# A change to a kernel

A Trainium2 kernel in raw Bass. Each change is traced through the code before it is run; then its result is given, and at the end why.

## The inputs

From the reference program:

~~~python
D_MODEL = 2048
BATCH = 1
SEQ = 256
DEPTH = 1
DEC_BATCH = 8
DEC_SEQ = 1
PAST_LEN = 2048
PAGE_SIZE = 128
S5_WIDTH = D_MODEL // 2
S5_GROUP = 16
S5_GROUPS = S5_WIDTH // S5_GROUP
S5_STATE = 64
HG_WIDTH = D_MODEL // 2
HG_HEAD_DIM = 128
HG_HEADS = HG_WIDTH // HG_HEAD_DIM
HG_CHUNK = 64
SPLIT_SIZES = (S5_WIDTH, HG_WIDTH, HG_WIDTH, HG_WIDTH, HG_WIDTH, D_MODEL, D_MODEL)
IN_COLS = sum(SPLIT_SIZES)
SPLIT_POINTS = tuple(np.cumsum(SPLIT_SIZES)[:-1].tolist())
N_GROUPS = 4
EXPERTS_PER_GROUP = 8
N_EXPERTS = N_GROUPS * EXPERTS_PER_GROUP
TOP_K = 2
D_EXPERT = 256
PLE_DIM = 256
DEEPNORM_ALPHA = (2 * DEPTH) ** 0.25
DEEPNORM_BETA = (8 * DEPTH) ** -0.25
LN_EPS = 1e-5
RMS_EPS = 1e-6
DT_MIN = 1e-3
DT_MAX = 1e-1
kernel_name = "s5_hgrn2_gated_parallel_hiermoe_decoder_step"
F32 = jnp.float32
~~~

The reference program's inputs, by name, type and shape:

~~~text
x_prompt: float32 [1, 256, 2048]
x_sample: float32 [8, 1, 2048]
p_prompt: float32 [1, 1, 256, 256]
p_sample: float32 [1, 8, 1, 256]
state_s5_re: float32 [1, 8, 64, 64]
state_s5_im: float32 [1, 8, 64, 64]
state_hgrn: float32 [1, 8, 8, 128, 128]
w_in: float32 [1, 2048, 9216]
s5_lambda_re: float32 [1, 64, 64]
s5_lambda_im: float32 [1, 64, 64]
s5_log_dt: float32 [1, 64]
s5_b_re: float32 [1, 64, 64, 16]
s5_b_im: float32 [1, 64, 64, 16]
s5_c_re: float32 [1, 64, 16, 64]
s5_c_im: float32 [1, 64, 16, 64]
s5_d: float32 [1, 1024]
s5_w_glu: float32 [1, 1024, 1024]
hg_lower_bounds: float32 [1, 1024]
hg_norm_gain: float32 [1, 128]
w_branch_a: float32 [1, 1024, 2048]
w_branch_b: float32 [1, 1024, 2048]
w_out: float32 [1, 2048, 2048]
ln1_gain: float32 [1, 2048]
ln1_bias: float32 [1, 2048]
w_group_router: float32 [1, 2048, 4]
b_group_router: float32 [1, 4]
w_expert_router: float32 [1, 2048, 32]
b_expert_router: float32 [1, 32]
w_exp_gate: float32 [1, 32, 2048, 256]
w_exp_up: float32 [1, 32, 2048, 256]
w_exp_down: float32 [1, 32, 256, 2048]
w_ple_proj: float32 [1, 256, 2048]
w_ple_gate: float32 [1, 2048, 2048]
ln2_gain: float32 [1, 2048]
ln2_bias: float32 [1, 2048]
~~~

## The kernel

This version passes the check below. Parts that the changes do not touch are left out, as marked.

~~~python
from contextlib import ExitStack
import numpy as np
import concourse.bass as bass
from concourse import mybir
F32 = mybir.dt.float32
F32R = mybir.dt.float32r
I32 = mybir.dt.int32
U32 = mybir.dt.uint32
ALU = mybir.AluOpType
ACT = mybir.ActivationFunctionType
AX_X = mybir.AxisListType.X
P = 128
D = 2048
KD = D // P
T = 256
NB = 8
NT = T + NB
HALF = 128
W = 1024
KW = W // P
NST = 32
HEADS = 8
HG = 4
GROUPS, EPG, FE = 4, 8, 256
NEXP = GROUPS * EPG
RM = 10
FILLERS = (40, 12)
FIXED = 8
WIDE = 12
PAIRS = [[2 * g, 2 * g + 1] for g in range(NEXP // 2)]
# ... lines 31 to 40 stand in the diff
NORM_ORDER = (2, 0, 1)
LEVELS = [1, 2, 4, 8, 16, 32, 64]
C_ID, C_LT, C_IO, C_MJ, C_MC, C_MB, C_CS = 0, 128, 256, 384, 388, 390, 392
C_RS = 408
C_MASK = C_RS + 512
C_END = C_MASK + 8 * 128
def shape_constants():
    r = np.arange(128)
    c = np.zeros((128, C_END), np.float32)
    c[:, C_ID:C_ID + 128] = np.eye(128)
    c[:, C_LT:C_LT + 128] = r[:, None] < r[None, :]
    c[:, C_IO:C_IO + 128] = r[None, :]
    c[:, C_MJ:C_MJ + 4] = (r[:, None] // 32) == np.arange(4)
    c[:, C_MC:C_MC + 2] = ((r[:, None] // 16) % 2) == np.arange(2)
    c[:, C_MB:C_MB + 2] = (r[:, None] // 64) == np.arange(2)
    for h in range(HG):
        c[:, C_CS + h * HG + h] = 1.0 / 128
        c[h, C_RS + h * 128:C_RS + (h + 1) * 128] = 1.0
    c[:, C_MASK:C_MASK + 128] = np.eye(128)
    for n, w in enumerate(LEVELS):
        s, t = r[:, None], r[None, :]
        c[:, C_MASK + (n + 1) * 128:C_MASK + (n + 2) * 128] = (
            (s // (2 * w) == t // (2 * w)) & (s // w % 2 == 0) & (t // w % 2 == 1))
    return c
RD = 4
RH = 2
BLK_IN, BLK_GLU, BLK_BB, BLK_BA, BLK_O, BLK_END = 0, 18, 20, 24, 28, 32
N_IN, N_GLU, N_BB, N_BA, N_O, N_END = 0, 72, 76, 84, 92, 108
SPLIT_IN = 8
def is_split(n):
# ... lines 71 to 73 left out
def build(nc, t, outs):
    base = (nc.sbuf_base + 63) // 64 * 64
    end = nc.sbuf_usable_end
    R_CONST = base
# ... lines 78 to 81 left out
    R_RAW = R_GAB + 2 * KD * NT * 4
    R_HI = R_RAW + RD * 8192
    R_AR = R_HI + RH * 8192
    assert R_AR + 59520 <= end
    used_const = [R_CONST]
    def at(name, off, shape, dt=F32):
        return nc.alloc_sbuf_tensor_at(name, shape, dt, offset=off)
    def const(name, shape, dt=F32):
        size = 4
        for s in shape[1:]:
            size *= s
        off = used_const[0]
        used_const[0] = off + (size + 31) // 32 * 32
        assert used_const[0] <= R_XT, name
        return at(name, off, shape, dt)
    ident = const("ident", [P, 128])
    lowtri = const("lowtri", [P, 128])
    iota = const("iota", [P, 128])
    ones = const("ones", [P, 128])
    small = const("small", [P, 24])
    maskJ, maskC, maskB = small[:, 0:4], small[:, 4:6], small[:, 6:8]
    colsel = small[:, 8:24].rearrange("p (h m) -> p h m", h=HG)
    rowsel_at = used_const[0]
    rowsel = const("rowsel", [HG, HG, 128])
    masks_at = used_const[0]
    masks = const("masks", [P, 8, 128])
    dskip = const("dskip", [P, KW])
    gnorm = const("gnorm", [P, 1])
    lbraw = const("lbraw", [P, KW])
    lb = const("lb", [P, KW])
# ... lines 112 to 118 stand in the diff
    ab = const("ab", [P, 2, NST])
    mag = const("mag", [P, NST])
    stats = const("stats", [P, 3, 4, 6])
    mv = const("mv", [P, 3, 2])
    rstd = const("rstd", [P, 3])
    nmr = const("nmr", [P, 3])
    XT = at("XT", R_XT, [P, KD, NT])
    U = at("U", R_Z, [P, KW, NT])
    Q = at("Q", R_Z + ZSZ, [P, KW, NT])
    FG = at("FG", R_Z + 2 * ZSZ, [P, KW, NT])
    IV = at("IV", R_Z + 3 * ZSZ, [P, KW, NT])
    G = at("G", R_Z + 4 * ZSZ, [P, KW, NT])
    GA = at("GA", R_GAB, [P, KD, NT])
    GB = at("GB", R_GAB + KD * NT * 4, [P, KD, NT])
    XH = at("XH", R_GAB, [P, KD, NT], F32R)
    XL = at("XL", R_GAB + KD * NT * 4, [P, KD, NT], F32R)
    raw = at("raw", R_RAW, [P, RD, 2048])
    lo = at("lo", R_RAW, [P, RD, 2048], F32R)
    hi = at("hi", R_HI, [P, RH, 2048], F32R)
    xtok = at("xtok", R_AR, [P, 3, D])
    Pr = at("Pr", R_AR, [P, NST, HALF])
    Pi = at("Pi", R_AR + 16384, [P, NST, HALF])
    BBT = at("BBT", R_AR + 32768, [P, 2, KW, 128])
    CT = at("CT", R_AR + 40960, [P, 2, KW, 128])
    wA = at("wA", R_AR + 49152, [P, 2, T])
    wB = at("wB", R_AR + 51200, [P, 2, T])
    ws = at("ws", R_AR + 53248, [P, 2, T])
    xst = at("xst", R_AR + 55296, [P, 2, 2, T])
    o = R_Z + 3 * ZSZ
    braw = at("braw", o, [P, 2, NST, 16])
# ... lines 149 to 184 left out
    YGL = at("YGL", R_AR + ZSZ, [P, KW, NT], F32R)
    YAH = at("YAH", R_AR + 2 * ZSZ, [P, KW, NT], F32R)
    YAL = at("YAL", R_AR + 3 * ZSZ, [P, KW, NT], F32R)
    YBH = at("YBH", R_AR + 4 * ZSZ, [P, KW, NT], F32R)
    YBL = at("YBL", R_AR + 5 * ZSZ, [P, KW, NT], F32R)
    MH = at("MH", R_Z + ZSZ, [P, KD, NT], F32R)
    ML = at("ML", R_Z + 3 * ZSZ, [P, KD, NT], F32R)
    htok = at("htok", R_AR, [P, 3, D])
    wrr = at("wrr", R_AR + 40960, [P, KD, 36])
    rbias = at("rbias", R_AR + 47104, [P, 36])
    pT = at("pT", R_AR + 50272, [P, 2, NT])
    ptok = at("ptok", R_AR + 52416, [P, 3, 256])
    HT = at("HT", R_XT, [P, KD, NT])
    plebuf = at("plebuf", sigtmp_at, [P, 4, NT])
    atok = at("atok", R_Z, [P, 3, D])
    hH = at("hH", R_AR + 24576, [P, 2, KD, 128], F32R)
    hL = at("hL", R_AR, [P, 2, KD, 128], F32R)
    hS = at("hS", R_AR + 52384, [P, KD, 128], F32R)
    assert R_AR + 52384 + 8192 <= end
    selm = at("selm", R_AR + 40960, [P, 2, 2, 256], F32R)
    sels = at("sels", R_AR + 45056, [P, 2, 256], F32R)
    SelT = at("SelT", R_AR + 47104, [P, 2, NT], F32R)
    outh = at("outh", R_AR + 16384, [P, 2, 512], F32R)
    outl = at("outl", R_AR + 20480, [P, 2, 512], F32R)
    Xg = at("Xg", R_Z + 24576, [P, KD, 256])
    mslot = [at(f"mslot{n}", off, [P, 2048]) for n, off in enumerate(
        [R_GAB + 8192 * q for q in range(4)] + [R_RAW + 8192 * q for q in range(4)] + [R_HI, R_HI + 8192])]
    gsil = at("gsil", masks_at, [P, FE])
    hid = at("hid", masks_at + 1024, [P, FE])
    hidT = at("hidT", masks_at + 2048, [P, 2, 128])
# ... lines 215 to 220 stand in the diff
    lnrow = at("lnrow", R_AR + 45568, [KD, 2, 128])
    wsum = at("wsum", R_AR + 46720, [P, 2, 36])
    wall = at("wall", R_AR + 47264, [P, 2, 36])
    diag = at("diag", sigtmp_at, [P, 2, NT])
    spread_ln = at("spread_ln", R_AR + 16384, [P, 2, NT])
    small_at = [rowsel_at]
    def router_small(name, shape, dt=F32):
        size = 4
        for x in shape[1:]:
            size *= x
        off = small_at[0]
        small_at[0] = off + (size + 31) // 32 * 32
        assert small_at[0] <= rowsel_at + 2048, name
        return at(name, off, shape, dt)
    logit = router_small("logit", [P, 3, 36])
    lg8 = router_small("lg8", [P, 3, 8])
    gmx = router_small("gmx", [P, 3, 8])
    gix = router_small("gix", [P, 3, 8], U32)
    gif = router_small("gif", [P, 3, 8])
    ing = router_small("ing", [P, 3, 8])
    emx = router_small("emx", [P, 3, 8])
    eix = router_small("eix", [P, 3, 8], U32)
    eif = router_small("eif", [P, 3, 8])
    gex = router_small("gex", [P, 3, 4])
    rsm = router_small("rsm", [P, 3, 8])
    ctmp = router_small("ctmp", [P, 3, 8])
    mem8 = router_small("mem8", [P, 2, 3, EPG])
    o = R_Z
    beats = at("beats", o, [P, NEXP - FIXED, NEXP - FIXED])
    key = at("key", o + 3200, [P, NEXP])
    place = at("place", o + 3328, [P, NEXP])
    whose = at("whose", o + 3456, [P, NEXP])
    total = at("total", o + 3584, [P, NEXP])
    choice = at("choice", o + 3712, [P, 2, 3, NEXP])
    spot = at("spot", o + 4480, [P, 2, 3, NEXP])
    spotid = at("spotid", o + 5248, [P, 2, 3])
    memn = at("memn", o + 5312, [P, 3, NEXP])
    over = at("over", o + 5696, [P, 6])
    inall = at("inall", o + 5728, [P, 3, NEXP])
    ln1 = const("ln1", [P, 2, KD])
    lnk = const("lnk", [P, 2, KD])
    warm = const("warm", [P, 1])
    oh = const("oh", [P, 3, GROUPS])
    mem = const("mem", [P, 3, NEXP])
    comb = const("comb", [P, 3, NEXP])
    rank = const("rank", [P, 3, NEXP])
    flagf = const("flagf", [P, 2])
    flag = const("flag", [P, 1], I32)
    order = const("order", [P, NEXP], I32)
    with ExitStack() as ctx:
        def sem(name):
            return ctx.enter_context(nc.semaphore(name))
        bank = [ctx.enter_context(nc.psum_tensor(f"bank{n}", [P, 512], F32)) for n in range(8)]
        s_const, s_id, s_vec = sem("const_loaded"), sem("identity_loaded"), sem("vectors_loaded")
# ... lines 275 to 280 stand in the diff
        acc_ready = sem("tile_summed")
        acc_read = [sem(f"bank{m}_read") for m in range(4)]
        sig_ready = sem("sigmoid_ready")
        misc_ready = sem("side_bank_ready")
        misc_read = {b: sem(f"side_bank{b}_read") for b in (4, 5, 6, 7)}
        chain = sem("vector_chain")
        xh_done, xt_done = sem("x_high_done"), sem("x_split_done")
        a_hi, a_lo, a_raw = sem("act_high"), sem("act_low"), sem("act_raw")
        s_ones = sem("ones_set")
        lb_diff, lb_exp = sem("lower_bound_diff"), sem("lower_bound_exp")
        dt_exp, dt_wide = sem("dt_exp"), sem("dt_wide")
        ang_ready, trig_done, abs_done = sem("angle_ready"), sem("trig_done"), sem("abs_done")
        tab_part, tab_done = sem("table_products"), sem("table_sums")
        blk_ready, ublk_ready = sem("block_forms_ready"), sem("sample_u_ready")
        bu_ready, bu_read = sem("bu_ready"), sem("bu_read")
        xt_ready, xt_used = sem("s5_x_ready"), sem("s5_x_used")
        yt_ready, gelu_done = sem("y_ready"), sem("gelu_done")
        outT, st_out = sem("states_transposed"), sem("stores_done")
        h_k, h_q, h_sc, h_scread = sem("hg_k_ready"), sem("hg_level_ready"), sem("hg_scores"), sem("hg_scores_read")
        h_kts, h_blk, h_new = sem("hg_k_decayed"), sem("hg_v_spread"), sem("hg_state_new")
        h_stq = [sem("hg_state_in0"), sem("hg_state_in1")]
        h_sto = [sem("hg_state_out0"), sem("hg_state_out1")]
        h_ms, h_sqrt, h_rstd = sem("hg_ms"), sem("hg_sqrt"), sem("hg_rstd")
        h_fin, h_done = sem("hg_final"), sem("hg_done")
        hpre, stat_done = sem("h_pre_ready"), sem("stats_taken")
        ln_var, ln_sq, ln_nmr = sem("variance"), sem("deviation"), sem("ln_scalars")
        gained = sem("gained")
        norm_act = sem("normalized")
        w_gained, diag_ready = sem("router_weights_scaled"), sem("diagonals_ready")
        ht_mul, ht_done = sem("features_normalized"), sem("features_ready")
# ... lines 311 to 352 left out
        misc = {}
# ... lines 354 to 356 left out
        def block_of(rnd, g):
            for blk, groups in enumerate(BLOCKS[rnd]):
                if g in groups:
                    return blk, groups.index(g), g == groups[-1]
# ... lines 361 to 378 left out
        for rnd, plan in enumerate(PLANS):
            for g, experts in enumerate(plan):
                for s in range(4):
# ... lines 382 to 384 left out
                    if rnd == 0 and g in PLE_AT:
                        ple_places(PLE_AT[g], PLE_SLICE.get(s, ()))
# ... lines 387 to 402 left out
        def side_read(eng, name):
            n, b, use = misc[name]
# ... lines 405 to 416 left out
        def _(pe):
            ring = [4, 5, 6, 7]
            def side(name):
# ... lines 420 to 422 left out
                misc[name] = (len(misc), b, uses[b])
# ... lines 424 to 428 left out
            def mm(out, w, x, start, stop):
                return nc.tensor.matmul(out, w, x, start=start, stop=stop)
# ... lines 431 to 435 left out
            for k in range(KD):
# ... lines 437 to 439 left out
                for tt, (t0, tn) in enumerate(TOK):
                    last = nc.tensor.transpose(b[:, t0:t0 + tn], xtok[0:tn, tt, k * 128:(k + 1) * 128],
                                               ident[0:tn, 0:tn])
# ... lines 443 to 486 left out
            def hgrn(hg, p):
                H0 = hg * HG
                if p == 0:
                    for c in range(2):
                        b = side(("v", hg, c))
                        for hh in range(HG):
                            last = nc.tensor.transpose(b[:, hh * 128:(hh + 1) * 128],
                                                       IV[:, H0 + hh, c * 128:(c + 1) * 128], ident[:, :])
                        last.then_inc(misc_ready, 1)
                    pe.wait_ge(h_k, hg + 1)
                    for name, src, h0 in (("sv", IV, H0), ("sk", kk, 0)):
                        b = side((name, hg))
                        for hh in range(HG):
                            last = nc.tensor.transpose(b[0:NB, hh * 128:(hh + 1) * 128],
                                                       src[:, h0 + hh, T:NT], ident[:, :])
# ... lines 502 to 518 left out
                if p == 8:
                    pe.wait_ge(h_kts, hg + 1)
                    for c in range(2):
                        b = side(("k", hg, c))
                        for hh in range(HG):
                            last = nc.tensor.transpose(b[:, hh * 128:(hh + 1) * 128],
                                                       kt[:, 0, hh, c * 128:(c + 1) * 128], ident[:, :])
# ... lines 526 to 570 left out
            for c in range(N_GLU):
                if c == 1:
                    pe.wait_ge(dt_wide, 1)
                    b = side("par")
                    for i in range(3):
                        last = nc.tensor.transpose(b[:, 32 * i:32 * i + 32], parnat[:, i, :],
                                                   ident[0:32, 0:32])
                    last.then_inc(misc_ready, 1)
                if c == 5 or c == 6:
                    pe.wait_ge(blk_ready, c - 4)
                    for ri in range(2):
                        for half in range(2):
                            b = side((c, ri, half))
                            for q in range(4):
                                k = half * 4 + q
                                last = nc.tensor.transpose(
                                    b[:, q * 128:(q + 1) * 128],
                                    yblk[:, ri].rearrange("p t c -> p (t c)")[:, k * 128:(k + 1) * 128],
                                    ident[:, :])
                            last.then_inc(misc_ready, 1)
                if c == 7:
                    b = side("s")
                    for q in range(4):
                        last = nc.tensor.transpose(b[:, q * 128:(q + 1) * 128], snat[:, q // 2, q % 2, :],
                                                   ident[:, :])
# ... lines 596 to 619 left out
                if c == S5_END:
# ... lines 621 to 624 left out
                    for ri in range(2):
                        last = nc.tensor.transpose(b[0:NST, ri * 128:(ri + 1) * 128], fin[:, ri, :],
                                                   ident[:, :])
                    last.then_inc(misc_ready, 1)
                    b = side("xso")
                    for q in range(4):
                        last = nc.tensor.transpose(b[:, q * 128:(q + 1) * 128],
                                                   xs[:, q // 2, (q % 2) * 128:(q % 2 + 1) * 128], ident[:, :])
# ... lines 633 to 665 left out
            for k in range(2):
                for tt, (t0, tn) in enumerate(TOK):
                    last = nc.tensor.transpose(b2[k][:, t0:t0 + tn], ptok[0:tn, tt, k * 128:(k + 1) * 128],
                                               ident[0:tn, 0:tn])
# ... lines 670 to 672 left out
            for i in range(2):
                last = nc.tensor.transpose(b[:, i * KD:(i + 1) * KD], lnrow[:, i, :], ident[0:KD, 0:KD])
# ... lines 675 to 685 left out
            def to_tokens(name, src, ready):
                def go(j):
                    pe.wait_ge(ready, j + 1)
                    for tt, (t0, tn) in enumerate(TOK):
                        b = side((name, j, tt))
                        for q in range(4):
                            last = nc.tensor.transpose(b[0:tn, q * 128:(q + 1) * 128],
                                                       src[:, 4 * j + q, t0:t0 + tn], ident[:, :])
# ... lines 694 to 697 left out
            def logits_by_token():
                b = side("log")
                pe.wait_ge(logT_read, 1)
                for tt, (t0, tn) in enumerate(TOK):
                    last = nc.tensor.transpose(b[0:tn, tt * 36:(tt + 1) * 36], logT[:, t0:t0 + tn],
                                               ident[0:36, 0:36])
# ... lines 704 to 764 left out
            def ple_tokens(cb):
                pe.wait_ge(ple_mul, 4 * cb + 4)
                for tt, (t0, tn) in enumerate(TOK):
                    b = side(("ple", cb, tt))
                    for q in range(4):
                        last = nc.tensor.transpose(b[0:tn, q * 128:(q + 1) * 128], plebuf[:, q, t0:t0 + tn],
                                                   ident[:, :])
# ... lines 772 to 778 left out
            def rest(j):
                for tt, (t0, tn) in enumerate(TOK):
                    b = side(("rest", j, tt))
                    for q in range(4):
                        last = nc.tensor.transpose(b[0:tn, q * 128:(q + 1) * 128], HT[:, 4 * j + q, t0:t0 + tn],
                                                   ident[:, :])
                    last.then_inc(misc_ready, 1)
            def slots(rnd, g):
# ... lines 787 to 792 left out
                for tt, (t0, tn) in enumerate(TOK):
                    last = nc.tensor.transpose(b[:, t0:t0 + tn], sel[tt], ident[0:tn, 0:tn])
# ... lines 795 to 899 left out
            def turn(rnd, g):
                b = side(("hid", rnd, g))
                pe.wait_ge(hid_done, first_group[rnd] + g + 1)
                for j in range(2):
                    last = nc.tensor.transpose(b[:, j * 128:(j + 1) * 128], hid[:, j * 128:(j + 1) * 128],
                                               ident[:, :])
                last.then_inc(misc_ready, 1)
            def expert_round(rnd):
                groups = len(PLANS[rnd])
# ... lines 909 to 913 left out
                for g in range(groups):
                    nxt = next_block(rnd, g)
                    def between(s):
                        if g >= 2 and s < 2:
                            scatter(rnd, g - 2, 2 * s)
                            scatter(rnd, g - 2, 2 * s + 1)
                        if (rnd, g) == (0, REST_AT):
                            rest(s)
                        if (rnd, g, s) == (0, 0, 1):
                            counts()
                        if nxt is not None:
                            gather(rnd, nxt, 2 * s)
                            gather(rnd, nxt, 2 * s + 1)
                        if s == 2:
                            slots(rnd, g)
                        if (rnd, g, s) == (0, 0, 2):
                            spread_scalars()
                        if (rnd, g, s) == (0, groups - 1, 3):
                            norm_rows(0)
                        if rnd == 0 and g in PLE_AT:
                            for kq in PLE_SLICE.get(s, ()):
                                ple_gate(PLE_AT[g], kq)
                            if s == 3:
                                ple_projection(PLE_AT[g])
                    gate_up(rnd, g, between)
                    if g:
                        down(rnd, g - 1)
                    if rnd == 0 and g in PLE_AT:
                        ple_tokens(PLE_AT[g])
                    turn(rnd, g)
                for nb in range(4):
# ... lines 945 to 956 stand in the diff
            more = pe.value_load(flag[0:1, 0:1], min_val=0, max_val=1)
            with pe.If(more > 0):
                for rnd in range(1, len(PLANS)):
                    expert_round(rnd)
                norm_rows(1)
        @block.sync
        def _(sp):
            cc = t["consts"]
            def small_inputs():
                with nc.allow_non_contiguous_dma(reason="three short vectors, a feature on each partition"):
                    sp.dma_start(dskip[:, :], t["s5_d"][0].rearrange("(k p) -> p k", p=P)).then_inc(s_vec, 16)
                    sp.dma_start(lbraw[:, :], t["hg_lower_bounds"][0].rearrange("(k p) -> p k", p=P)).then_inc(
                        s_vec, 16)
                    sp.dma_start(gnorm[:, :], t["hg_norm_gain"][0].rearrange("(k p) -> p k", p=P)).then_inc(s_vec, 16)
                for i, n in enumerate(("s5_b_re", "s5_b_im")):
                    sp.dma_start(braw[:, i], t[n][0].rearrange("(t g) n c -> (g n) t c", g=2)).then_inc(s_bc, 16)
                for i, n in enumerate(("s5_c_re", "s5_c_im")):
                    sp.dma_start(craw[:, i], t[n][0].rearrange("(k g) c n -> (g c) k n", g=8)).then_inc(s_bc, 16)
                for i, n in enumerate(("state_s5_re", "state_s5_im")):
                    sp.dma_start(snat[:, i], t[n][0].rearrange("(r b) (t g) n -> (b t) r (g n)", r=2, g=2)).then_inc(
                        s_bc, 16)
                sp.dma_start(lowtri[:, :], cc[:, C_LT:C_LT + 128]).then_inc(s_const, 16)
                sp.dma_start(iota[:, :], cc[:, C_IO:C_IO + 128]).then_inc(s_const, 16)
                sp.dma_start(small[:, :], cc[:, C_MJ:C_MJ + 24]).then_inc(s_const, 16)
                sp.dma_start(rowsel[:, :, :], cc[0:HG, C_RS:C_RS + 512].rearrange("p (h n) -> p h n", h=HG)).then_inc(
                    s_const, 16)
                sp.dma_start(masks[:, :, :], cc[:, C_MASK:C_END].rearrange("p (h n) -> p h n", h=8)).then_inc(
                    s_const, 16)
            sp.dma_start(ident[:, :], cc[:, C_ID:C_ID + 128]).then_inc(s_id, 16)
            for i in range(2):
# ... lines 987 to 1024 left out
            def expert_round(rnd):
# ... lines 1026 to 1048 left out
                for g in range(len(plan)):
# ... lines 1050 to 1053 left out
                    for s in range(4):
                        gate_up_load(g, s)
                        if rnd == 0 and g in PLE_AT:
                            ple_load(PLE_AT[g], PLE_SLICE.get(s, ()))
# ... lines 1058 to 1079 left out
        def _(pool):
            def state_view(x, h):
                return x[0, :, h].rearrange("b k v -> k b v")
            for k in range(KD):
                side_read(pool, ("x", k))
                nc.gpsimd.tensor_tensor(XL[:, k, :], XT[:, k, :], XH[:, k, :].bitcast(F32),
                                        ALU.subtract).then_inc(xt_done, 1)
            pool.wait_ge(trig_done, 3)
            for n, w in enumerate(LEVELS[:-1]):
                cr = Pr[:, :, w - 1:w].to_broadcast([P, NST, w])
                ci = Pi[:, :, w - 1:w].to_broadcast([P, NST, w])
                for i, (dst, x, y, op) in enumerate(((Pr, cr, ci, ALU.subtract), (Pi, ci, cr, ALU.add))):
# ... lines 1092 to 1109 left out
            for h in range(HEADS):
# ... lines 1111 to 1113 left out
                if h + 2 < HEADS:
                    pool.wait_ge(misc_ready, misc[("o", hg, hh)][0] + 1)
# ... lines 1116 to 1137 left out
            for i, n in enumerate(("ln2_gain", "ln2_bias")):
                pool.dma_start(ln2row[8 * i:8 * i + 8, :], t[n][0].rearrange("(r n) -> r n", r=8)).then_inc(ln2_ld, 16)
# ... lines 1140 to 1150 left out
        def _(act):
            def side(name):
                n, b, use = misc[name]
                act.wait_ge(misc_ready, n + 1)
                return bank[b], misc_read[b]
            for k in range(KD):
                b, read = side(("x", k))
                nc.scalar.activation(XH[:, k, :], b[:, 0:NT], ACT.Copy).then_inc(xh_done, 1)
                if k == 7:
                    act.wait_ge(landed[0], 16)
                    nc.scalar.activation(hi[:, 0, :], raw[:, 0, :], ACT.Copy).then_inc(hi_done, 1)
            act.wait_ge(s_par, 48)
            nc.scalar.activation(dtn[:, :], dtn[:, :], ACT.Exp).then_inc(dt_exp, 1)
            def high(n):
# ... lines 1165 to 1169 left out
                nc.scalar.activation(hi[:, s % RH, :], raw[:, n % RD, :], ACT.Copy).then_inc(hi_done, 1)
            def hgrn(hg, p):
                if p == 0:
                    for n, name in enumerate((("v", hg, 0), ("v", hg, 1), ("sv", hg), ("sk", hg))):
                        b, read = side(name)
                        if n < 2:
                            nc.scalar.activation(vtok[:, n].rearrange("p h v -> p (h v)"), b[:, :],
                                                 ACT.Copy).then_inc(read, 1)
                        else:
                            nc.scalar.activation((svtok, sktok)[n - 2][:, :], b[0:NB, :], ACT.Copy).then_inc(
                                read, 1)
                if p == 8:
                    for c in range(2):
                        b, read = side(("k", hg, c))
                        nc.scalar.activation(ktok[:, c].rearrange("p h v -> p (h v)"), b[:, :],
                                             ACT.Copy).then_inc(read, 1)
                if p == 9:
                    b, read = side(("S", hg, 0))
                    nc.scalar.activation(S0[:, :, :].rearrange("p h v -> p (h v)"), b[:, :],
                                         ACT.Copy).then_inc(read, 1)
                if 11 <= p <= 14:
                    hh = p - 11
                    b, read = side(("o", hg, hh))
                    nc.scalar.activation(O4[:, hh, :], b[:, 0:NT], ACT.Copy)
# ... lines 1194 to 1197 left out
            for c in range(N_GLU):
# ... lines 1199 to 1211 left out
                if c == 5 or c == 6:
                    for ri in range(2):
                        for half in range(2):
                            b, read = side((c, ri, half))
                            dst = (BBT, CT)[c - 5][:, ri, half * 4:half * 4 + 4, :].rearrange("p k n -> p (k n)")
                            nc.scalar.activation(dst, b[:, :], ACT.Copy,
                                                 scale=-1.0 if c == 6 and ri else 1.0).then_inc(read, 1)
                if c == 7:
                    b, read = side("s")
                    nc.scalar.activation(sT[:, :, :].rearrange("p r n -> p (r n)"), b[:, :], ACT.Copy).then_inc(
# ... lines 1222 to 1227 left out
                if c % 4 == 3:
                    for m in range(4):
# ... lines 1230 to 1244 left out
                        nc.scalar.activation(dst, src, ACT.Copy if z in (0, 3) else ACT.Sigmoid).then_inc(
                            acc_read[m], 1)
            def bulk(xh, xraw, ready):
                act.wait_ge(*ready)
                nc.scalar.activation(xh, xraw, ACT.Copy).then_inc(a_hi, 1)
# ... lines 1250 to 1255 left out
            for n in range(N_GLU, N_END):
# ... lines 1257 to 1272 left out
                if n == N_O:
                    for k in range(2):
                        b, read = side(f"p{k}")
                        nc.scalar.activation(pT[:, k, :], b[:, 0:NT], ACT.Copy).then_inc(read, 1)
                def to_htok(j):
                    for tt, (t0, tn) in enumerate(TOK):
                        b, read = side(("h", j, tt))
                        act.wait_ge(stat_done, 3 * j + tt + 1)
                        nc.scalar.activation(by_feature(htok[0:tn, tt, :])[:, 32 * j:32 * j + 32, :],
                                             b[0:tn, :].rearrange("p (f k) -> p f k", k=KD),
                                             ACT.Copy).then_inc(read, 1)
# ... lines 1284 to 1288 left out
                if n == N_END - 1:
                    to_htok(3)
                    act.wait_ge(logT_done, 1)
                    nc.scalar.activation(logT[:, :], bank[7][0:36, 0:NT], ACT.Copy).then_inc(logT_read, 1)
# ... lines 1293 to 1305 left out
            nc.scalar.activation(hS[0:NB], by_k(htok[0:NB, 2, :]), ACT.Copy).then_inc(h_high, 1)
            for tt in range(2):
                nc.scalar.activation(hH[:, tt], by_k(htok[:, tt, :]), ACT.Copy).then_inc(h_high, 1)
# ... lines 1309 to 1315 left out
            def ple_sigmoid(cb):
                if cb:
                    act.wait_ge(misc_ready, misc["ple", cb - 1, 2][0] + 1)
# ... lines 1319 to 1324 left out
            def slots(rnd, g):
                b, read = side(("st", rnd, g))
                nc.scalar.activation(SelT[:, g % 2, :], b[:, 0:NT], ACT.Copy).then_inc(read, 1)
# ... lines 1328 to 1330 left out
                for i in range(ne):
                    rows = slice(width * i, width * (i + 1))
                    last = nc.scalar.activation(combg[rows, g % 2:g % 2 + 1], b[rows, i:i + 1], ACT.Copy)
                last.then_inc(read, 1)
            def gather(rnd, blk, u):
                b, read = side(("ga", rnd, blk, u))
                n = 128 * len(BLOCKS[rnd][blk])
                for k in range(2 * u, 2 * u + 2):
                    cs = slice(k % 2 * 256, k % 2 * 256 + n)
                    last = nc.scalar.activation(Xg[:, k, 0:n], b[:, cs], ACT.Identity, bias=ln1[:, 1, k:k + 1],
                                                scale=ln1[:, 0, k:k + 1])
                last.then_inc(read, 1)
            def store(rnd, g):
                for nb in range(4):
                    down_done(act, rnd, g, nb)
                    if nb >= 2:
                        act.wait_ge(misc_ready, misc["sc", rnd, g, nb - 2, 2][0] + 1)
                    elif first_group[rnd] + g:
                        act.wait_ge(misc_ready, misc[("sc", *group_before(rnd, g), nb + 2, 2)][0] + 1)
                    else:
                        act.wait_ge(sel_ready, 2)
                    nc.scalar.activation(outh[:, nb % 2, :], bank[nb][:, :], ACT.Copy).then_inc(out_high, 1)
            def silu(rnd, g):
                gate_up_done(act, rnd, g)
                nc.scalar.activation(gsil[:, :], bank[4][:, 0:FE], ACT.Silu).then_inc(silu_done, 1)
            def turn(rnd, g):
                b, read = side(("hid", rnd, g))
                nc.scalar.activation(hidT[:, :, :].rearrange("p j s -> p (j s)"), b[:, 0:256], ACT.Copy).then_inc(
                    read, 1)
            def expert_round(rnd):
                groups = len(PLANS[rnd])
                if rnd == 1:
                    act.wait_ge(f_out, 6)
                for u in range(8):
                    gather(rnd, 0, u)
# ... lines 1366 to 1371 stand in the diff
                        features()
                    for u in range(early):
                        gather(rnd, nxt, u)
                    slots(rnd, g)
                    silu(rnd, g)
                    if (rnd, g) == (0, groups - 1):
                        norm_rows(0)
                    for u in range(early, 8 if nxt is not None else early):
                        gather(rnd, nxt, u)
                    if rnd == 0 and g in PLE_AT:
                        ple_sigmoid(PLE_AT[g])
                    turn(rnd, g)
                store(rnd, groups - 2)
                store(rnd, groups - 1)
            def norm_rows(again):
                for r in range(8):
                    b, read = side(("row", again, r))
                    if r == 0:
                        gate_up_done(act, *((4, len(PLANS[4]) - 1) if again else (0, len(PLANS[0]) - 1)))
                    nc.scalar.activation(ln2[:, r // 4, (r % 4) * 512:(r % 4 + 1) * 512], b[:, :],
                                         ACT.Copy).then_inc(read, 1)
            def final_norm(again):
                act.wait_ge(f_var, again + 1)
                nc.scalar.activation(rstd[:, :], rstd[:, :], ACT.Sqrt).then_inc(f_sq, 1)
            expert_round(0)
            nc.scalar.activation(warm[:, :], ones[:, 0:1], ACT.Sqrt)
            final_norm(0)
            act.wait_ge(flag_ready, 1)
            more = act.value_load(flag[0:1, 0:1], min_val=0, max_val=1)
            with act.If(more > 0):
                for rnd in range(1, len(PLANS)):
                    expert_round(rnd)
                norm_rows(1)
                final_norm(1)
        @block.vector
        def _(dve):
            v = nc.vector
            count = [0]
            told = flagf[:, 1:2]
            def link(ins):
                count[0] += 1
                ins.then_inc(chain, 1)
            def settle():
                dve.wait_ge(chain, count[0])
            def side(name):
                n, b, use = misc[name]
                dve.wait_ge(misc_ready, n + 1)
                return bank[b], misc_read[b]
            def low(n):
                s = split_count(n)
                dve.wait_ge(hi_done, s + 1)
                v.tensor_tensor(lo[:, n % RD, :], raw[:, n % RD, :], hi[:, s % RH, :].bitcast(F32),
                                ALU.subtract).then_inc(lo_done, 1)
# ... lines 1425 to 1431 left out
            def lower_bounds():
# ... lines 1433 to 1437 left out
                link(v.tensor_tensor(lb[:, :], oml[:, :], oml[:, :], ALU.subtract))
# ... lines 1439 to 1441 left out
            def params_1():
# ... lines 1443 to 1452 left out
                link(v.tensor_scalar(par[:, 6], par[:, 6], magic, None, ALU.subtract))
# ... lines 1454 to 1460 left out
            def params_2():
# ... lines 1462 to 1482 left out
                link(v.tensor_tensor(par[:, 12], par[:, 12], par[:, 13], ALU.subtract))
# ... lines 1484 to 1487 left out
            def input_matrix():
# ... lines 1489 to 1491 left out
                for ri, (x, y, op) in enumerate(((0, 1, ALU.subtract), (1, 0, ALU.add))):
# ... lines 1493 to 1510 left out
            def last_powers(i):
# ... lines 1512 to 1516 left out
                dst, x, y, op = ((Pr, cr, ci, ALU.subtract), (Pi, ci, cr, ALU.add))[i]
# ... lines 1518 to 1529 left out
            def sample_states():
# ... lines 1531 to 1536 left out
                for ri, (x, y, op) in enumerate(((ar, ai, ALU.subtract), (ai, ar, ALU.add))):
# ... lines 1538 to 1548 left out
            def s5(tau):
# ... lines 1550 to 1563 left out
                link(v.tensor_tensor(wA[:, 1], wA[:, 1], wB[:, 0], ALU.subtract))
# ... lines 1565 to 1568 left out
                for h in range(2):
# ... lines 1570 to 1577 left out
                    link(v.tensor_tensor(x[:, 0, hs], x[:, 0, hs], wB[:, 1, hs], ALU.subtract))
# ... lines 1579 to 1649 left out
            def spread(hg, hh):
                side_read(dve, ("sv", hg))
                v.tensor_tensor(svblk[:, :, :],
                                svtok[:, hh * 128:(hh + 1) * 128].unsqueeze(1).to_broadcast([NB, NB, 128]),
                                ident[0:NB, 0:NB].unsqueeze(2).to_broadcast([NB, NB, 128]),
# ... lines 1655 to 1740 left out
            for c in range(N_GLU):
# ... lines 1742 to 1747 left out
                if c == 1:
                    params_1()
                    dve.wait_ge(s_vec, 48)
                    v.tensor_tensor(lbraw[:, :], lbraw[:, :], lbraw[:, :], ALU.subtract).then_inc(lb_diff, 1)
# ... lines 1752 to 1789 left out
            for i in range(2):
                js = slice(4 * i, 4 * i + 4)
                dve.wait_ge(a_hi, 1 + i)
                v.tensor_tensor(YGL[:, js, :], U[:, js, :], YGH[:, js, :].bitcast(F32),
                                ALU.subtract).then_inc(a_lo, 1)
            dve.wait_ge(a_hi, 3)
            v.tensor_tensor(YBL[:, :, :], G[:, :, :], YBH[:, :, :].bitcast(F32), ALU.subtract).then_inc(a_lo, 1)
            def groups_of_tokens():
# ... lines 1798 to 1819 left out
                v.tensor_tensor(gex[:, :, :], logit[:, :, 0:4], gmx[:, :, 0:1].to_broadcast([P, 3, 4]),
                                ALU.subtract).then_inc(gm_neg, 1)
# ... lines 1822 to 1828 left out
            def experts_of_tokens():
# ... lines 1830 to 1841 left out
                v.tensor_tensor(rsm[:, :, 0], emx[:, :, 1], emx[:, :, 0], ALU.subtract).then_inc(e_diff, 1)
# ... lines 1843 to 1871 left out
            def order_of_experts():
                n = NEXP - FIXED
                later = slice(FIXED, NEXP)
                link(v.scalar_tensor_tensor(out=key[:, :], in0=total[:, :], scalar=float(NEXP),
                                            in1=iota[:, 0:NEXP], op0=ALU.mult, op1=ALU.subtract))
# ... lines 1877 to 1948 left out
            def select(rnd, blk):
                plan = PLANS[rnd]
                groups = BLOCKS[rnd][blk]
                if blk >= 2:
                    dve.wait_ge(misc_ready, misc["cg", rnd, BLOCKS[rnd][blk - 2][-1]][0] + 1)
                n, width = 128 * len(groups), 128 // len(plan[groups[0]])
                ne = n // width
                buf, es = blk % 2, slice(plan[groups[0]][0], plan[groups[0]][0] + ne)
# ... lines 1957 to 1975 left out
            for n in range(N_GLU, N_END):
                for ahead in ahead_of(n):
                    low(ahead)
                if N_GLU < n <= N_BB and n % 2 == 0:
# ... lines 1980 to 1982 left out
                    v.tensor_tensor(YAL[:, js, :], U[:, js, :], YAH[:, js, :].bitcast(F32),
                                    ALU.subtract).then_inc(a_lo, 1)
                if N_BA < n <= N_O and n % 2 == 0:
# ... lines 1986 to 1988 left out
                    v.tensor_tensor(ML[:, js, :], GA[:, js, :], MH[:, js, :].bitcast(F32),
                                    ALU.subtract).then_inc(a_lo, 1)
# ... lines 1991 to 2071 left out
            def diagonals():
                for i, scalar in enumerate((rstd, nmr)):
                    for tt, (t0, tn) in enumerate(TOK):
                        last = v.tensor_scalar(diag[0:tn, i, t0:t0 + tn], ident[0:tn, 0:tn], scalar[0:tn, tt:tt + 1],
                                               None, ALU.mult)
                last.then_inc(diag_ready, 1)
            def h_low(tt, half):
                ks = slice(8 * half, 8 * half + 8)
                v.tensor_tensor(hL[:, tt, ks], by_k(htok[:, tt, :])[:, ks], hH[:, tt, ks].bitcast(F32),
                                ALU.subtract).then_inc(split_done, 1)
            def h_lows():
                dve.wait_ge(h_high, 3)
                dve.wait_ge(misc_ready, misc["ga", 0, 0, 7][0] + 1)
                v.tensor_tensor(hS[32:32 + NB], by_k(htok[0:NB, 2, :]), hS[0:NB].bitcast(F32),
                                ALU.subtract).then_inc(split_done, 1)
# ... lines 2087 to 2112 left out
            def ple_add(cb):
                for tt, (t0, tn) in enumerate(TOK):
                    b, read = side(("ple", cb, tt))
                    cs = slice(cb * 512, (cb + 1) * 512)
                    v.tensor_tensor(atok[0:tn, tt, cs], atok[0:tn, tt, cs], b[0:tn, :], ALU.add).then_inc(read, 1)
                for tt in range(3):
                    side_read(dve, ("ple", cb, tt))
# ... lines 2120 to 2141 left out
            def store(rnd, g, nb):
                dve.wait_ge(out_high, 4 * (first_group[rnd] + g) + nb + 1)
                v.tensor_tensor(outl[:, nb % 2, :], bank[nb][:, :], outh[:, nb % 2, :].bitcast(F32),
                                ALU.subtract).then_inc(out_low, 1)
            def give_back(rnd, g, more=False):
                store(rnd, g, 0)
                store(rnd, g, 1)
                scatter(rnd, g, 0)
                store(rnd, g, 2)
                scatter(rnd, g, 1)
                if more:
                    rest(0)
                store(rnd, g, 3)
                scatter(rnd, g, 2)
                scatter(rnd, g, 3)
                if more:
                    for j in range(1, 4):
                        rest(j)
            def hidden(rnd, g):
                dve.wait_ge(silu_done, first_group[rnd] + g + 1)
                side_read(dve, ("cg", rnd, g))
                v.scalar_tensor_tensor(out=hid[:, :], in0=bank[4][:, FE:2 * FE], scalar=combg[:, g % 2:g % 2 + 1],
                                       in1=gsil[:, :], op0=ALU.mult, op1=ALU.mult).then_inc(hid_done, 1)
            def expert_round(rnd):
                groups = len(PLANS[rnd])
                if rnd:
                    for tt, (t0, tn) in enumerate(TOK):
                        for cs, taken in ((slice(0, FIXED), 64 if rnd > 1 else 32), (slice(FIXED, WIDE), 64),
                                          (slice(WIDE, NEXP), 64 if rnd > 1 else 32)):
                            link(v.tensor_scalar(rank[0:tn, tt, cs], rank[0:tn, tt, cs], -float(taken), None,
                                                 ALU.add))
                    settle()
                    dve.wait_ge(misc_ready, misc["cg", rnd - 1, len(PLANS[rnd - 1]) - 1][0] + 1)
# ... lines 2175 to 2182 stand in the diff
                    if (rnd, g) == (0, 0):
                        features()
                    nxt = next_block(rnd, g)
                    if nxt is not None and nxt + 1 < len(BLOCKS[rnd]):
                        select(rnd, nxt + 1)
                    if rnd == 0 and g in PLE_AT:
                        ple_product(PLE_AT[g])
                        ple_add(PLE_AT[g])
                give_back(rnd, groups - 2)
                if rnd == 0:
                    last_give_back(groups - 1)
                else:
                    give_back(rnd, groups - 1)
            tail = sem("final_chain")
            done = [0]
            def final_link(ins):
                done[0] += 1
                ins.then_inc(tail, 1)
            def row_statistics(nb):
                for tt, (t0, tn) in enumerate(TOK):
                    final_link(v.bn_stats(stats[0:tn, tt, nb, :], atok[0:tn, tt, nb * 512:(nb + 1) * 512]))
            def last_give_back(g):
                store(0, g, 0)
                store(0, g, 1)
                scatter(0, g, 0)
                scatter(0, g, 1)
                side_read(dve, ("sc", 0, g, 0, 2))
                side_read(dve, ("sc", 0, g, 0, 1))
                side_read(dve, ("sc", 0, g, 0, 0))
                row_statistics(0)
                store(0, g, 2)
                for tt in range(3):
                    side_read(dve, ("sc", 0, g, 1, tt))
                row_statistics(1)
                scatter(0, g, 2)
                store(0, g, 3)
                for tt in range(3):
                    side_read(dve, ("sc", 0, g, 2, tt))
                row_statistics(2)
                scatter(0, g, 3)
                row_statistics(3)
            def final_norm(again):
# ... lines 2225 to 2238 left out
                for tt, (t0, tn) in enumerate(TOK):
                    for step in range(2):
                        for half in range(2):
                            cs = slice(1024 * half, 1024 * (half + 1))
                            if step == 0:
                                v.scalar_tensor_tensor(out=ynorm[0:tn, tt, cs], in0=atok[0:tn, tt, cs],
                                                       scalar=mv[0:tn, tt, 0:1], in1=ln2[0:tn, 0, cs],
                                                       op0=ALU.subtract, op1=ALU.mult).then_inc(gained, 1)
# ... lines 2247 to 2281 left out
~~~

## The check

Each version is built for the chip and then run in the instruction-level simulator with its race detector on. The run must end, and the outputs must be finite and agree with the reference within bounds. A version can fail by a data race, a semaphore race, a deadlock, NaN or inf, wrong values, a read of memory that it has not written, or a refusal by the build. The simulator fills memory that was never written with NaN and refuses most reads of bytes that still belong to an earlier tile.

## Change 1, to the kernel above

~~~diff
--- before.py
+++ after.py
@@ -31,10 +31,10 @@
 QUADS = [[WIDE + 4 * g + i for i in range(4)] for g in range((NEXP - WIDE) // 4)]
 PLANS = [[[0, 1, 2, 3], [4, 5, 6, 7]] + QUADS[:2] + PAIRS[4:6] + QUADS[2:]] + [PAIRS] * 4
 BLOCKS = [[[0, 1], [2, 3], [4, 5], [6, 7], [8]]] + [[[2 * b, 2 * b + 1] for b in range(len(PAIRS) // 2)]] * 4
-PLE_AT = {2: 0, 3: 1, 6: 2, 7: 3}
-REST_AT = 8
+PLE_AT = {1: 0, 2: 1, 6: 2, 7: 3}
+REST_AT = 3
 FIRST_GATHER = {0: (0, 1, 2), 1: (3, 4), 2: (5, 6, 7), 3: ()}
-PLE_SLICE = {1: (0,), 2: (1,), 3: (2, 3)}
+PLE_SLICE = {1: (0,), 2: (1, 2), 3: (3,)}
 ALPHA = 2.0 ** 0.25
 LN_EPS, RMS_EPS = 1e-5, 1e-6
 TOK = [(0, 128), (128, 128), (256, 8)]
@@ -112,7 +112,9 @@
     oml = const("oml", [P, KW])
     sigtmp_at = used_const[0]
     sigtmp = const("sigtmp", [P, 2, NT])
+    xs_at = used_const[0]
     xs = const("xs", [P, 2, 256])
+    fin_at = used_const[0]
     fin = const("fin", [P, 2, NST])
     finT_at = used_const[0]
     finT = const("finT", [NST, 2, 128])
@@ -215,6 +217,9 @@
     combg = at("combg", masks_at + 3072, [P, 2])
     ln2 = at("ln2", R_Z + 24576, [P, 2, D])
     ln2row = at("ln2row", finT_at, [16, 256])
+    rowhi = at("rowhi", xs_at, [16, 256], F32R)
+    rowlo = at("rowlo", xs_at + 1024, [16, 256], F32R)
+    pick = at("pick", fin_at, [16, 16], F32R)
     ynorm = at("ynorm", R_GAB, [P, 3, D])
     logT = at("logT", R_Z + 40960, [36, NT])
     wrb = at("wrb", R_AR + 43264, [P, KD, 36])
@@ -275,6 +280,7 @@
         s_x = [sem("x_left_loaded"), sem("x_right_loaded")]
         s_par, s_bc = sem("s5_params_loaded"), sem("s5_bc_loaded")
         ln_ld, p_ld, r_ld, ln2_ld = sem("ln1_loaded"), sem("p_loaded"), sem("router_loaded"), sem("ln2_loaded")
+        row_high, row_low = sem("norm_rows_high"), sem("norm_rows_low")
         landed = [sem(f"chunk_landed{s}") for s in range(RD)]
         m_land = [sem(f"expert_chunk_landed{n}") for n in range(RM)]
         hi_done, lo_done, chunk_used = sem("high_done"), sem("low_done"), sem("chunk_used")
@@ -945,12 +951,13 @@
                     scatter(rnd, groups - 2, nb)
                 down(rnd, groups - 1, lambda nb: scatter(rnd, groups - 1, nb))
             def norm_rows(again):
-                pe.wait_ge(ln2_ld, 32)
+                pe.wait_ge(row_low, 1)
                 for r in range(8):
                     b = side(("row", again, r))
                     for q in range(2):
-                        last = mm(b[:, q * 256:(q + 1) * 256], ident[0:16, 2 * r + q:2 * r + q + 1].to_broadcast([16, 128]),
-                                  ln2row[:, :], True, True)
+                        one = pick[:, 2 * r + q:2 * r + q + 1].to_broadcast([16, 128])
+                        mm(b[:, q * 256:(q + 1) * 256], one, rowhi[:, :], True, False)
+                        last = mm(b[:, q * 256:(q + 1) * 256], one, rowlo[:, :], False, True)
                     last.then_inc(misc_ready, 1)
             expert_round(0)
             pe.wait_ge(flag_ready, 1)
@@ -1366,6 +1373,11 @@
                 for g in range(groups):
                     nxt = next_block(rnd, g)
                     early = 6 if nxt is not None else 0
+                    if (rnd, g) == (0, groups - 1):
+                        act.wait_ge(ln2_ld, 32)
+                        act.wait_ge(misc_ready, misc["ple", 3, 2][0] + 1)
+                        nc.scalar.activation(pick[:, :], ident[0:16, 0:16], ACT.Copy)
+                        nc.scalar.activation(rowhi[:, :], ln2row[:, :], ACT.Copy).then_inc(row_high, 1)
                     if g >= 2:
                         store(rnd, g - 2)
                     if (rnd, g) == (0, 1):
@@ -2175,8 +2187,12 @@
                     select(rnd, 0)
                     select(rnd, 1)
                 for g in range(groups):
-                    if (rnd, g) == (0, 2):
+                    if (rnd, g) == (0, 1):
                         dve.wait_ge(zeroed, 6)
+                    if (rnd, g) == (0, groups - 1):
+                        dve.wait_ge(row_high, 1)
+                        v.tensor_tensor(rowlo[:, :], ln2row[:, :], rowhi[:, :].bitcast(F32),
+                                        ALU.subtract).then_inc(row_low, 1)
                     if g >= 2:
                         give_back(rnd, g - 2, (rnd, g) == (0, REST_AT))
                     hidden(rnd, g)
~~~

### Trace

1. The diff, hunk by hunk.
   - `PLE_AT` moves blocks 0 and 1 from groups 2, 3 to groups 1, 2. `REST_AT` goes from 8 to 3. `PLE_SLICE` moves slice 2 from step 3 to step 2.
   - Offsets `xs_at` and `fin_at` are recorded.
   - New SBUF views: `rowhi`, `rowlo` (16 x 256, F32R) and `pick` (16 x 16, F32R).
   - New semaphores `row_high` and `row_low`.
   - PE `norm_rows`: the wait is on `row_low`, and two F32R matmuls replace one fp32 matmul.
   - ACT at (0, 8): two waits, then writes of `pick` and `rowhi`.
   - DVE: the `zeroed` wait moves from group 2 to group 1, and `rowlo` is written at (0, 8).

2. Bytes of the new views. Relative to `sigtmp_at`, `sigtmp` takes 2*264*4 = 2112, `xs` takes 2112..4160, `fin` 4160..4416, and `finT` starts at 4416. So `rowhi` is 2112..3136, `rowlo` 3136..4160, `pick` 4160..4224. `ln2row` at `finT_at` is 4416..5440 and is disjoint. `plebuf` is 4*264*4 = 4224 bytes, 0..4224, so it covers all three new views. `diag` is 0..2112 and touches none.

3. Can `rowhi` land while `plebuf` is still read? The last PLE block is 3, at group 7. DVE's product there feeds PE, which runs `pe.wait_ge(ple_mul, 4 * cb + 4)` and transposes `plebuf`. ACT runs `act.wait_ge(misc_ready, misc["ple", 3, 2][0] + 1)` before `pick` and `rowhi`. The ("ple",3,2) tile is the third token tile, so all transposes of block 3 are behind it; the Trainium skill's TensorE page states that MATMULs complete in program order. DVE writes `rowlo` only after `row_high`, so it inherits that order. The overlap is closed. Later rounds run no PLE (`rnd == 0 and g in PLE_AT`), so the views survive to `norm_rows(1)`.

4. Who writes each operand before PE reads it? `ln2row` comes from two DMAs of 16 each; `act.wait_ge(ln2_ld, 32)` is the full count. ACT writes `pick`, then `rowhi` with `row_high`; DVE waits `row_high` 1, then writes `rowlo` with `row_low`; PE waits `row_low` 1. `pick` has no increment of its own, but it precedes `rowhi` on the ScalarE queue, which the skill's PSUM page calls strict FIFO. All three are written as F32R by compute engines, and both matmul operands are F32R on partitions 0..15.

5. Is the PSUM accumulation sound? For row r, q = 0 writes columns 0..255 with start, then adds `rowlo`; q = 1 starts on columns 256..511 of the same bank. The second start clears written-bits for the whole bank, but by the skill's PSUM rule it does not clear data, and group q = 0 has already had its last add. For r = 7, q = 1 the column is 2*7+1 = 15, inside `pick`. High plus low restores the row nearly to fp32.

6. Deadlock around group 8? ACT reaches its new waits after `turn(0, 7)`, whose PE transpose follows `ple_tokens(3)` in PE order; the wait is already met by then. DVE reaches group 8 after `ple_add(3)`, then waits on ACT's `rowhi`, which needs nothing from DVE group 8. PE needs `row_low` only at s = 3 of group 8. ACT's `store(0, 6)` comes after `rowhi` and needs no earlier DVE group-8 work. No cycle appears.

7. `REST_AT` = 3: do the orders of PE and DVE match? PE at group 3: s = 0 scatters 0, 1 of group 1, then `rest(0)`; s = 1 scatters 2, 3, then `rest(1)`; s = 2 `rest(2)`; s = 3 `rest(3)`. DVE's `give_back(0, 1, True)`: scatter 0, scatter 1, `rest(0)`, scatter 2, scatter 3, `rest(1..3)`. The same order.
   Unlike group 8, group 3 may also interleave gathers of block 2. ACT stores group 1 first (nb = 2 waits for scatter 0 of the group, nb = 3 for scatter 1, both issued in s = 0), then reads gathers 0..5, slots, silu, and gathers 6, 7. PE's gather tiles wait for banks freed by DVE's `rest` or ACT's earlier reads. Silu needs gate_up to finish, and that does not need gathers 6 and 7 to be read first as long as banks can hold them; `rest(3)` is freed by DVE without silu. It closes on the printed order, though the ring of side banks in this phase is left out.

8. Does `rest` at group 3 read `HT` too early? `rest` has no wait in its body. `HT` is made by `features()` on DVE in group 0 and on ACT at group 1. ACT issues `features()` at group 1 ahead of `silu(0, 1)`, and PE's later work depends on ACT: scatters for group 1 need `outh`, written by `store(0, 1)` at ACT group 3, long after `features()` in the FIFO. PE's `scatter(0, 1, 0)` precedes `rest(0)`, and DVE's own part precedes its `store`. So any ACT or DVE writer of `HT` is ordered by that path.

9. PLE at group 1: is `plebuf` free of `diag`? PE reads `diag` in `spread_scalars()` at (0, 0, 2). ACT's `ple_sigmoid(0)` follows `silu(0, 1)`, which waits for gate_up of group 1, later on PE. Closed. Block 1's sigmoid waits for ("ple", 0, 2), so the buffer's reuse at group 2 is held too.

10. `ple_gate(0)` at group 1, s = 1 needs `HT`; its wait is left out. ACT's `features()` at group 1 comes before that group's gathers and relies on DVE's group-0 `features()`, so PE waiting there would not starve it. Sync and PE share the order (gate_up slice, then PLE slices) from the same tables, so moving slice 2 shifts loader and consumer together.

11. `atok` is first touched by `ple_add(0)` at DVE group 1. The `zeroed` wait, count 6, moves to the top of that group, before `hidden(0, 1)`, so the additions are covered. The question left is whether the zeroing depends on DVE work at group 1 or later, which would hang. The writer of `zeroed` and its waits are in left-out lines. The group-1 bank reuse in `ple_gate` and `down(0, 0)` is likewise unprinted.

12. Weighing. The riskiest new access is ACT's write of `rowhi` and `pick` over `plebuf`, closed by the wait on `misc["ple", 3, 2]`. The early `atok` additions are closed by the moved `zeroed` wait. No printed line leads to a fault; the residue is hidden waits for PLE at group 1. The forecast is a pass, with a hang or race there as the remaining risk.

Verdict before the run: it passes the check (chance of passing: 76 in 100).

### Result

The version passed the check. It also gave the right result on a Trainium2 chip.

## Why change 1 passed

A near version read memory that it had not written, or went out of bounds:

~~~text
RuntimeError: Attempt to read data for sbuf tensor pick_167 (id: 124) accessed memory that's potentially conflicting with
  - plebuf_138 (line 88, 
~~~

From that version to this one:

~~~diff
--- before.py
+++ after.py
@@ -1374,4 +1374,9 @@
                     nxt = next_block(rnd, g)
                     early = 6 if nxt is not None else 0
+                    if (rnd, g) == (0, groups - 1):
+                        act.wait_ge(ln2_ld, 32)
+                        act.wait_ge(misc_ready, misc["ple", 3, 2][0] + 1)
+                        nc.scalar.activation(pick[:, :], ident[0:16, 0:16], ACT.Copy)
+                        nc.scalar.activation(rowhi[:, :], ln2row[:, :], ACT.Copy).then_inc(row_high, 1)
                     if g >= 2:
                         store(rnd, g - 2)
@@ -1386,8 +1391,4 @@
                     for u in range(early, 8 if nxt is not None else early):
                         gather(rnd, nxt, u)
-                    if (rnd, g) == (0, 3):
-                        act.wait_ge(ln2_ld, 32)
-                        nc.scalar.activation(pick[:, :], ident[0:16, 0:16], ACT.Copy)
-                        nc.scalar.activation(rowhi[:, :], ln2row[:, :], ACT.Copy).then_inc(row_high, 1)
                     if rnd == 0 and g in PLE_AT:
                         ple_sigmoid(PLE_AT[g])
@@ -2189,4 +2190,8 @@
                     if (rnd, g) == (0, 1):
                         dve.wait_ge(zeroed, 6)
+                    if (rnd, g) == (0, groups - 1):
+                        dve.wait_ge(row_high, 1)
+                        v.tensor_tensor(rowlo[:, :], ln2row[:, :], rowhi[:, :].bitcast(F32),
+                                        ALU.subtract).then_inc(row_low, 1)
                     if g >= 2:
                         give_back(rnd, g - 2, (rnd, g) == (0, REST_AT))
@@ -2197,8 +2202,4 @@
                     if nxt is not None and nxt + 1 < len(BLOCKS[rnd]):
                         select(rnd, nxt + 1)
-                    if (rnd, g) == (0, 3):
-                        dve.wait_ge(row_high, 1)
-                        v.tensor_tensor(rowlo[:, :], ln2row[:, :], rowhi[:, :].bitcast(F32),
-                                        ALU.subtract).then_inc(row_low, 1)
                     if rnd == 0 and g in PLE_AT:
                         ple_product(PLE_AT[g])
~~~

The near version broke on storage. Relative to `sigtmp_at`, `plebuf` (`[P, 4, NT]`, fp32) covers bytes 0 to 4224. `rowhi` is 2112 to 3136, `rowlo` 3136 to 4160 and `pick` 4160 to 4224, so all three lie inside it.

The near version wrote `pick` and `rowhi` at `(rnd, g) == (0, 3)`. `PLE_AT` still runs blocks 2 and 3 at groups 6 and 7, and these write `plebuf` again before PE reads `pick` at group 8. The message names this pair: a read of `pick_167` conflicting with `plebuf_138`. The run stopped there; `rowhi` and `rowlo` share the exposure, since the same PLE blocks write over them before PE's matmuls (the message reports no read of them; DVE's read of `rowhi` at group 3 came before those blocks).

The passing version writes at group 8, after the last PLE block, behind `act.wait_ge(misc_ready, misc["ple", 3, 2][0] + 1)`. PE transposes `plebuf` only after `ple_mul`, and that third tile is the last of block 3, so the last read is over. DVE writes `rowlo` after `row_high`, and PE waits `row_low`. No later round runs PLE, so the bytes survive for `norm_rows(1)`. The deciding rule, a refused read of bytes taken over by another tensor, comes from the message and the stated check; the overlap comes from the code's offsets.

The trace in hindsight. Steps 2 and 3 decided it: the overlap in bytes and the `misc["ple", 3, 2]` wait.

Step 6 has one false phrase: `store(0, 6)` "needs no earlier DVE group-8 work". For nb = 2 it waits on `misc["sc", 0, 6, 0, 2]`, a PE scatter that likely consumes `outl` (its body is left out), which DVE writes in group 8's `give_back`. No cycle follows, because `rowhi` precedes that store and is all that DVE's new wait needs.

Steps 8, 9 and 10 rested on left-out bodies of `features`, `spread_scalars` and `ple_gate`; step 7 on the unseen ring rule; step 11 on the unseen writer of `zeroed`. The pass settles these for the simulator, and the reported chip run gave the right result.

To carry over. When new tensors are laid over a scratch buffer, compute the bytes and check that the buffer's last write and last read, over all groups up to the new tensors' last read, precede the new write, by a wait or an explicit drain.
